# A change to a kernel

A Trainium2 kernel in Tile for eight cores. Each change is traced through the code before it is run; then its result is given, and at the end why.

## The inputs

From the reference program:

~~~python
D_MODEL = 1024
BATCH = 1
SEQ = 512
DEPTH = 1
CHUNK = 64
POOL_WINDOWS = (2, 4, 8, 16)
N_POOL_GROUPS = len(POOL_WINDOWS)
POOL_WIDTH = D_MODEL // 2
POOL_GROUP_DIM = POOL_WIDTH // N_POOL_GROUPS
SSM_HEAD_DIM = 64
SSM_WIDTH = 3 * D_MODEL // 2
SSM_HEADS = SSM_WIDTH // SSM_HEAD_DIM
SSM_GROUPS = 4
SSM_STATE = 128
CONV_WIDTH = 4
MIX_WIDTH = POOL_WIDTH + SSM_WIDTH
CONV_CHANNELS = SSM_WIDTH + 2 * SSM_GROUPS * SSM_STATE
IN_PROJ_WIDTH = POOL_WIDTH + SSM_WIDTH + CONV_CHANNELS + SSM_HEADS
D_FF = 2816
FFN_RES_WEIGHT = 0.5
N_SUBLAYERS = 3
NORM_EPS = 1e-5
kernel_name = "hybrid_pool_ssd_macaron_adaln_block"
_first_inputs = setup_float32
~~~

The reference program's inputs, by name, type and shape, before any split over the cores:

~~~text
x: bfloat16 [1, 512, 1024]
c: bfloat16 [1, 1024]
w_ada: bfloat16 [1, 1024, 9216]
b_ada: bfloat16 [1, 9216]
norm_g: bfloat16 [1, 3, 1024]
ffn1_in: bfloat16 [1, 1024, 5632]
ffn1_out: bfloat16 [1, 2816, 1024]
w_in: bfloat16 [1, 1024, 4632]
w_pool: bfloat16 [1, 4, 128, 128]
pool_scale: bfloat16 [1, 512]
conv_w: bfloat16 [1, 4, 2560]
conv_b: bfloat16 [1, 2560]
dt_bias: bfloat16 [1, 24]
a_log: bfloat16 [1, 24]
d_skip: bfloat16 [1, 24]
ssm_norm_g: bfloat16 [1, 1536]
w_out: bfloat16 [1, 2048, 1024]
ffn2_in: bfloat16 [1, 1024, 5632]
ffn2_out: bfloat16 [1, 2816, 1024]
final_g: bfloat16 [1024]
~~~

## The kernel

This version passes the check below. Parts that the changes do not touch are left out, as marked.

~~~python
import ml_dtypes
import numpy as np
import concourse.bass as bass
import concourse.tile as tile
from concourse import mybir
BF, F32 = mybir.dt.bfloat16, mybir.dt.float32
AF = mybir.ActivationFunctionType
ALU = mybir.AluOpType
AX = mybir.AxisListType
CORE8 = ("core_a", "core_b", "hbm")
GROUPS = [list(range(8))]
EPS = 1e-5
NH = 2
T = 256
J = 32
def input_shard_spec():
    return {
        "c": (None, CORE8),
        "w_ada": (None, CORE8, None),
        "ffn1_out": (None, CORE8, None),
        "ffn2_out": (None, CORE8, None),
        "w_pool": (None, ("core_a", "core_b"), None, "hbm"),
# ... lines 23 to 30 left out
    ident = np.eye(128, dtype=np.float32)
# ... lines 32 to 42 left out
        bands.append(np.concatenate([first, rest, prev], axis=1))
# ... lines 44 to 49 left out
def kernel(tc, ins, outs):
# ... lines 51 to 59 left out
    with ExitStack() as es:
        pool = es.enter_context(tc.sbuf_pool(name="sbuf", bufs=1))
        work = es.enter_context(tc.sbuf_pool(name="work", bufs=2))
        psum = es.enter_context(tc.psum_pool(name="psum", bufs=8))
        def pt(shape, dt, name):
            return pool.tile(shape, dt, name=name)
        def ps(dt=F32, cols=512):
            return psum.tile([128, cols], dt, name="ps", tag="ps")
        def bk(v):
            return v.unsqueeze(2).to_broadcast([128, 8, J])
        def bj(v):
            return v.unsqueeze(1).to_broadcast([128, 8, J])
        def b3(v, n):
            return v.unsqueeze(2).to_broadcast([128, 3, n])
        crow = pt([1, 128], BF, "crow")
        ADA_N = [16, 8, 24, 24]
        ADA_B = [0, 16, 24, 48]
        wa = [pt([128, 128 * n], BF, f"wa{i}") for i, n in enumerate(ADA_N)]
        x_sb = [pt([128, 2, 1024], BF, f"x{h}") for h in range(NH)]
        x_own = pt([64, 1024], BF, "x_own")
        rowsA = pt([104, 128], BF, "rowsA")
# ... lines 81 to 88 left out
        wtm = pt([128, 8, 387], BF, "wtm")
        wpool = pt([128, 64], BF, "wpool")
        wo = pt([128, 2, 1024], BF, "wo")
        w2, w2o = w1, w1o
        ident, upper, lower, ones, forbid = (tabs[:, a, :] for a in range(5))
        ada_r = [pt([128, 8, n], F32, f"ada_r{i}") for i, n in enumerate(ADA_N)]
        rs_r = [[pt([128, 8, T], BF, f"rs{s}{h}") for h in range(NH)] for s in range(2)] + [None]
        ag_r = [[pt([128, 8 * J, 8], BF, f"ag{s}{h}") for h in range(NH)] for s in range(2)]
        ss_r = [pt([128, 8, 2], F32, f"ss{h}") for h in range(NH)]
        LAST = [(0, 0, 32), (1, 0, 16), (1, 16, 16)]
        rs_r[2] = [pt([128, 8, 8 * n], BF, f"rs2{i}") for i, (_, _, n) in enumerate(LAST)]
        fin_r = [pt([4 * n, 8, 256], BF, f"fin{i}") for i, (_, _, n) in enumerate(LAST)]
        bufs = ada_r + sum(rs_r, []) + sum(ag_r, []) + ss_r + fin_r
        es.enter_context(tc.manual_schedule())
        cc = es.enter_context(tc.collective(replica_groups=GROUPS, shared_outs=[b[:] for b in bufs], sems=len(bufs)))
        sem_of = {id(b): s for b, s in zip(bufs, cc.sems)}
        def gather(dst, src, pattern="R p f -> S p R f", view=None):
            n = cc.remote_dma_broadcast_einops(dst[:] if view is None else view, src, remote_sem=sem_of[id(dst)], repeat=pattern)
            cc.wait_inc(sem_of[id(dst)], n, acquire=[dst[:]])
        def alltoall(dst, src):
            n = cc.remote_dma_broadcast_einops(dst[:], src, remote_sem=sem_of[id(dst)], rearrange="R p S f -> S p R f")
            cc.wait_inc(sem_of[id(dst)], n, acquire=[dst[:]])
        queue = []
        WINDOW = 4
        def sync_dep(inst, on, why):
            tc.add_manual_dep(inst.ins, on.ins.name, mybir.DependencyInfo(mybir.DependencyClass.Sync, mybir.DependencyReason.DATA), reason=why)
        def load(dst, src, behind=None, window=None):
            window = window or WINDOW
            i = nc.sync.dma_start(out=dst, in_=src)
            if behind is not None:
                sync_dep(i, behind, "load gate")
            elif len(queue) >= window:
                sync_dep(i, queue[-window], "load window")
            queue.append(i)
        w_ada = ins["w_ada"][0]
        def load_ada(i, parts, behind=None):
            n = 128 * ADA_N[i] // parts
            for q in range(parts):
                load(wa[i][:, q * n:q * n + n], w_ada[:, 128 * ADA_B[i] + q * n:128 * ADA_B[i] + q * n + n], behind)
                behind = None
        def load_x(h):
            load(x_sb[h][:], ins["x"][0, T * h:T * h + T, :].rearrange("(a p) d -> p a d", a=2))
        def load_ffn_in(dst, src, windows=(WINDOW,) * 8, pause=0, between=None):
            f = src[0].rearrange("(k p) (g f) -> p k g f", p=128, g=2)
            for i, (k, window) in enumerate(zip((0, 4, 1, 5, 2, 6, 3, 7), windows)):
                if between and i == pause:
                    between()
                load(dst[:, k, :].rearrange("p (g f) -> p g f", g=2), f[:, k, :, bass.ds(sp * 352, 352)], window=window)
        def load_ffn_out(dst, src):
            for k in range(2):
                load(dst[:, k, :], src[0, 128 * k:128 * k + 128, :])
            load(dst[0:96, 2, :], src[0, 256:352, :])
        wi = ins["w_in"][0].rearrange("(k p) f -> p k f", p=128)
        sg = sp // 2
        def load_w_in(dst, off, n, step):
            for k in range(0, 8, step):
                load(dst[:, k:k + step, :], wi[:, k:k + step, bass.ds(off, n)])
        def small_loads1():
            nc.gpsimd.dma_start(out=rowsA[0:72, :], in_=ins["b_ada"][0].rearrange("(m p) -> m p", p=128))
            nc.gpsimd.dma_start(out=rowsA[72:96, :], in_=ins["norm_g"][0].rearrange("s (m p) -> (s m) p", p=128))
            nc.gpsimd.dma_start(out=rowsA[96:104, :], in_=ins["final_g"].rearrange("(m p) -> m p", p=128))
            nc.gpsimd.dma_start(out=rowsB[20:21, :], in_=ins["ssm_norm_g"][:, 0:128])
            nc.gpsimd.dma_start(out=rowsB[21:22, 0:64], in_=ins["ssm_norm_g"][:, 128:192])
            nc.gpsimd.dma_start(out=rowsB[21:22, 64:128], in_=ins["pool_scale"][:, :])
        def small_loads2():
            cw, cb = ins["conv_w"][0], ins["conv_b"]
            xs0 = gp * 192
            bg = (gp // 2) * 128
            chan = [(xs0, 128), (xs0 + 128, 64), (bg + 1536, 128), (bg + 2048, 128)]
            for i, (o, n) in enumerate(chan):
                nc.gpsimd.dma_start(out=rowsB[4 * i:4 * i + 4, 0:n], in_=cw[:, bass.ds(o, n)])
                nc.gpsimd.dma_start(out=rowsB[16 + i:17 + i, 0:n], in_=cb[:, bass.ds(o, n)])
        def small_loads3():
            for i, nm in enumerate(("dt_bias", "a_log", "d_skip")):
                nc.gpsimd.dma_start(out=small[:, i, :], in_=ins[nm][:, :].to_broadcast([128, 3]))
            nc.gpsimd.dma_start(out=sel[:], in_=t_pair[bass.ds(gp, 1), :, :].rearrange("o p a -> (o p) a"))
            nc.gpsimd.dma_start(out=bands[:], in_=t_bands[bass.ds(gp // 2, 1), :, :].rearrange("o p (a b) -> (o p) a b", a=3))
# ... lines 166 to 176 left out
        WINDOW = 3
# ... lines 178 to 187 left out
        def late_loads(behind):
            wout = ins["w_out"][0]
            load(wo[:, 0, :], wout[bass.ds(sp * 192 + 512, 128), :], behind)
            load(wo[0:64, 1, :], wout[bass.ds(sp * 192 + 640, 64), :])
            load(wo[64:128, 1, :], wout[bass.ds(sp * 64, 64), :])
            load_ada(3, 3)
            load_ffn_in(w2, ins["ffn2_in"])
            load_ffn_out(w2o, ins["ffn2_out"])
        warm = pt([128, 512], BF, "warm")
        unit = pt([1, 1], BF, "unit")
        nc.vector.memset(unit[:], 1.0)
        nc.vector.memset(warm[:], 0.0)
        def spin(n):
            pw = psum.tile([128, 512], F32, name="ps", tag="ps")
            for _ in range(n):
                nc.tensor.matmul(pw[:, :], warm[:, 0:128], warm[:], start=True, stop=True)
        nc.scalar.preload_act_table(AF.Silu)
        csil = pt([128, 1], BF, "csil")
        spin(5)
        pc = psum.tile([128, 512], F32, name="ps", tag="ps")
        nc.tensor.matmul(pc[:, 0:1], crow[:, :], unit[:, :], start=True, stop=True)
        spin(3)
        modv = pt([128, 72], F32, "modv")
        gs = pt([128, 3, 8], F32, "gs")
        hgate = pt([128, 3, 8], F32, "hgate")
        cols = pt([128, 128], F32, "cols")
        def ada_send(i, copy=nc.scalar.copy):
            n = ADA_N[i]
            p = ps()
            for m in range(n):
                nc.tensor.matmul(p[:, m:m + 1], wa[i][:, m * 128:m * 128 + 128], csil[:], start=True, stop=True)
            part = work.tile([128, n], F32, name="part", tag=f"part{i}", bufs=1)
            copy(part[:], p[:, 0:n])
            gather(ada_r[i], part[:])
        def ada_recv(i):
            n, base = ADA_N[i], ADA_B[i]
            red = work.tile([128, n], F32, name="red", tag=f"red{i}", bufs=1)
            nc.vector.tensor_reduce(red[:], ada_r[i][:].rearrange("p r n -> p n r"), axis=AX.X, op=ALU.add)
            nc.vector.tensor_tensor(modv[:, base:base + n], red[:], cols[:, base:base + n], op=ALU.add)
        def shift(s, k):
            return modv[:, 24 * s + k:24 * s + k + 1]
        def make_gs(s):
            nc.vector.scalar_tensor_tensor(gs[:, s, :], modv[:, 24 * s + 8:24 * s + 16], 1.0, cols[:, 72 + 8 * s:80 + 8 * s], op0=ALU.add, op1=ALU.mult)
        def make_gate(s, f):
            nc.vector.tensor_scalar(hgate[:, s, :], modv[:, 24 * s + 16:24 * s + 24], f, None, op0=ALU.mult)
        def cols_a():
            p = ps(BF, 128)
            nc.tensor.transpose(p[:, 0:104], rowsA[:, :], ident[0:104, 0:104])
            nc.vector.tensor_copy(cols[:, 0:104], p[:, 0:104])
        def cols_b():
            p = ps(BF, 128)
            nc.tensor.transpose(p[:, 0:22], rowsB[:, :], ident[0:22, 0:22])
            nc.vector.tensor_copy(cols[:, 104:126], p[:, 0:22])
        def rsqrt_steps(src, count, n, res):
            v, y, e, r = (work.tile([128, n], F32, name=f"rs_{m}", tag=f"rs_{m}{n}") for m in "vyer")
            nc.vector.tensor_scalar(v[:], src, 64.0 / 9.0 / count, EPS * 64.0 / 9.0, op0=ALU.mult, op1=ALU.add)
            yield
            nc.vector.tensor_scalar(y[:].bitcast(mybir.dt.int32), v[:].bitcast(mybir.dt.int32), -0.5, 1597463007.0, op0=ALU.mult, op1=ALU.add)
            yield
            nc.vector.tensor_tensor(e[:], y[:], y[:], op=ALU.mult)
            yield
            nc.vector.tensor_tensor(e[:], e[:], v[:], op=ALU.mult)
            yield
            nc.vector.scalar_tensor_tensor(r[:], e[:], -10.0 / 3.0, e[:], op0=ALU.add, op1=ALU.mult)
            yield
            nc.vector.scalar_tensor_tensor(r[:], r[:], 5.0, y[:], op0=ALU.add, op1=ALU.mult)
            res.append(r)
        def rsqrt_of_mean(src, count, n):
            res = []
            for _ in rsqrt_steps(src, count, n, res):
                pass
            return res[0]
        hT1 = pt([128, 8, 2 * T], BF, "hT1")
        def norm1_pre(h):
            ssq = work.tile([128, 2], F32, name="ssq")
            xn = x_sb[h]
            junk = [hT1[:, 4 * a:4 * a + 4, T * h:T * h + T] for a in range(2)]
            xv = [xn[:, a, :].rearrange("p (k t) -> p k t", k=4) for a in range(2)]
            nc.scalar.activation(junk[0], xv[0], AF.Square, accum_out=ssq[:, 0:1])
            nc.vector.scalar_tensor_tensor(junk[1], xv[1], 1.0, xv[1], op0=ALU.mult, op1=ALU.mult, accum_out=ssq[:, 1:2])
            yield
            rstd = rsqrt_of_mean(ssq[:], 1024, 2)
            for a in range(2):
                yield
                nc.vector.tensor_scalar(xn[:, a, :], x_sb[h][:, a, :], rstd[:, a:a + 1], None, op0=ALU.mult)
        def norm1_t(h):
            xn = x_sb[h]
            banks = []
            for kk in range(2):
                p = psum.tile([128, 4, T], BF, name="ps", tag="ps")
                banks.append(p)
                for k4 in range(4):
                    k = 4 * kk + k4
                    for a in range(2):
                        nc.tensor.transpose(p[:, k4, a * 128:a * 128 + 128], xn[:, a, k * 128:k * 128 + 128], ident)
            return banks
        KORD = [0, 4, 1, 5, 2, 6, 3, 7]
        def norm1_evict(h, banks):
            for k in KORD:
                dst, src = hT1[:, k, T * h:T * h + T], banks[k // 4][:, k % 4, :]
                if k < 4:
                    nc.vector.tensor_scalar(dst, src, gs[:, 0, k:k + 1], shift(0, k), op0=ALU.mult, op1=ALU.add)
                else:
                    nc.scalar.activation(dst, src, AF.Identity, bias=shift(0, k), scale=gs[:, 0, k:k + 1])
                    yield
        MJ = [128, 128, 96]
        def swish_mul(u, j, pa, pb):
            m = MJ[j]
            sa = work.tile([128, T], F32, name="sa", bufs=3)
            nc.scalar.activation(sa[0:m, :], pa[0:m, 0:T], AF.Silu)
            nc.vector.tensor_tensor(u[0:m, j, :], sa[0:m, :], pb[0:m, 0:T], op=ALU.mult)
        def ffn_in_kouter(w, rhs, u):
            pa, pb = [ps() for _ in range(3)], [ps() for _ in range(3)]
            def mm(i, j):
                k = KORD[i]
                for dst, off in ((pa[j], 0), (pb[j], 352)):
                    nc.tensor.matmul(dst[0:MJ[j], 0:T], w[:, k, off + 128 * j:off + 128 * j + MJ[j]], rhs(k), start=i == 0, stop=i == 7)
            for i in range(6):
                for j in range(3):
                    mm(i, j)
                    yield
            for j in range(3):
                mm(6, j)
                mm(7, j)
                swish_mul(u, j, pa[j], pb[j])
                if j < 2:
                    yield
        def ffn_in(w, rhs, u):
            for j in range(3):
                m = MJ[j]
                pa, pb = ps(), ps()
                for dst, off in ((pa, 0), (pb, 352)):
                    for k in range(8):
                        nc.tensor.matmul(dst[0:m, 0:T], w[:, k, off + 128 * j:off + 128 * j + m], rhs(k), start=k == 0, stop=k == 7)
                        if k == 3:
                            yield
                    if off:
                        swish_mul(u, j, pa, pb)
                    yield
        def out_proj(s, h, ktiles, j0=0, nj=J):
            ys = work.tile([128, 8, 8, nj], BF, name="ys", tag=f"ys{nj}", bufs=2)
            nk = len(ktiles)
            for d0 in range(0, 8, 4):
                p = [ps() for _ in range(4)]
                def mm(d, i):
                    w, act = ktiles[i]
                    rhs = act.rearrange("p (s j) -> p s j", s=8)[:, :, j0:j0 + nj]
                    nc.tensor.matmul(p[d][:, 0:8 * nj], w[:, (d0 + d) * 128:(d0 + d) * 128 + 128], rhs, start=i == 0, stop=i == nk - 1)
                for i in range(nk - 1):
                    for d in range(4):
                        mm(d, i)
                for d in range(4):
                    mm(d, nk - 1)
                    dst, src, scale = ys[:, :, d0 + d, :], p[d][:, 0:8 * nj].rearrange("p (s j) -> p s j", s=8), hgate[:, s, d0 + d:d0 + d + 1]
                    if d % 2 == 0:
                        nc.vector.tensor_scalar(dst, src, scale, None, op0=ALU.mult)
                    else:
                        nc.scalar.activation(dst, src, AF.Copy, scale=scale)
                if d0 == 4:
                    alltoall(rs_r[s][h + (j0 > 0)], ys[:].rearrange("p s d j -> p s (d j)"))
                yield
        xT = [pt([128, 8, J], F32, f"xT{h}") for h in range(NH)]
        def own_xT():
            p = psum.tile([128, 8, 64], BF, name="ps", tag="ps")
            for k in range(8):
                nc.tensor.transpose(p[:, k, :], x_own[:, k * 128:k * 128 + 128], ident[0:64, 0:64])
            for h in range(NH):
                nc.vector.tensor_copy(xT[h][:], p[:, :, 32 * h:32 * h + 32])
        last_add = [None]
        def reduce_norm(src, x, nj, res, fine):
            p = ps()
            for r in range(8):
                nc.tensor.matmul(p[:, 0:8 * nj], ident, src[:, r, :], start=r == 0, stop=r == 7)
            last_add[0] = nc.vector.tensor_tensor(x, x, p[:, 0:8 * nj].rearrange("p (k j) -> p k j", k=8), op=ALU.add)
            sq = work.tile([128, 8, nj], BF, name="sq", tag=f"sq{nj}")
            nc.scalar.activation(sq[:], x, AF.Square)
            yield
            q = ps()
            for k in range(8):
                nc.tensor.matmul(q[:, 0:nj], ones, sq[:, k, :], start=k == 0, stop=k == 7)
            for _ in rsqrt_steps(q[:, 0:nj], 1024, nj, res):
                if fine:
                    yield
        def norm_gather(s, h, fine=False):
            res = []
            rn = reduce_norm(rs_r[s][h], xT[h][:], J, res, fine)
            next(rn)
            yield
            xg = work.tile([128, 8, J], F32, name="xg")
            nc.gpsimd.tensor_tensor(xg[:], xT[h][:], bk(gs[:, s + 1, :]), op=ALU.mult)
            yield from rn
            if fine:
                yield
            rstd = res[0]
            t1 = work.tile([128, 8, J], F32, name="t1")
            nc.vector.tensor_tensor(t1[:], xg[:], bj(rstd[:]), op=ALU.mult)
            if fine:
                yield
            hs = work.tile([128, J, 8], BF, name="hs", bufs=2)
            sh = modv[:, 24 * (s + 1):24 * (s + 1) + 8]
            nc.vector.tensor_tensor(hs[:].rearrange("p j k -> p k j"), t1[:], bk(sh), op=ALU.add)
            dst = ag_r[s][h]
            gather(dst, hs[:].rearrange("p j k -> p (j k)"), view=dst[:].rearrange("p (r j) k -> p r (j k)", r=8))
            yield
        conv_d = pt([128, 4, 4, 128], BF, "conv_d")
        smallf = pt([128, 3, 3], F32, "smallf")
# ... lines 394 to 396 left out
        CM = [(256, 128), (384, 64), (0, 128), (128, 128)]
# ... lines 398 to 404 left out
        neg_half = pt([128, 2], F32, "neg_half")
        yT = [pt([128, 2, T], BF, f"yT{h}") for h in range(NH)]
        def conv_diagonals(*which):
            for i in which:
                for tp in range(4):
                    nc.gpsimd.tensor_scalar(conv_d[:, i, tp, :], ident, cols[:, 104 + 4 * i + tp:105 + 4 * i + tp], 0.0, op0=ALU.mult, op1=ALU.add)
        def clear():
            nc.gpsimd.memset(dsk[:], 0.0)
            nc.gpsimd.memset(dsk_full[:], 0.0)
            nc.gpsimd.memset(neg_half[:], -0.5)
            for z in zf:
                nc.gpsimd.memset(z[:], 0.0)
            for i in range(4):
                nc.gpsimd.memset(cu[i][:, 0:3], 0.0)
        def mixer_consts():
            nc.vector.tensor_copy(smallf[:], small[:])
            for hd in range(3):
                q0 = 64 * (hd % 2)
                nc.vector.tensor_scalar(dsk[q0:q0 + 64, 64 * hd:64 * hd + 64], ident[q0:q0 + 64, q0:q0 + 64], smallf[q0:q0 + 64, 2, hd:hd + 1], 0.0, op0=ALU.mult, op1=ALU.add)
            for hd in range(2):
                q0 = 64 * hd
                nc.vector.tensor_scalar(dsk_full[q0:q0 + 64, q0:q0 + 64], ident[q0:q0 + 64, q0:q0 + 64], smallf[q0:q0 + 64, 2, hd:hd + 1], 0.0, op0=ALU.mult, op1=ALU.add)
        zf = [pt([128, 4 * (8 * n + 1)], BF, f"zf{i}") for i, (_, _, n) in enumerate(LAST)]
        keep = {0: {}, 1: {}}
        def mix_tm(h):
            hh = ag_r[0][h]
            dtr = keep[h]["dtr"] = work.tile([128, 2, 3], F32, name="dtr")
            for c in range(2):
                p = ps()
                for k in range(8):
                    nc.tensor.matmul(p[:, 0:323], hh[:, 128 * c:128 * c + 128, k], wtm[:, k, 0:323], start=k == 0, stop=k == 7)
                nc.vector.tensor_tensor(dtr[:, c, :], p[:, 128:131], smallf[:, 0, :], op=ALU.add)
                keep[h]["zcopy"] = nc.vector.tensor_copy(zu[:, 2 * h + c, :], p[:, 0:323])
                yield
        def exp_table():
            nc.scalar.preload_act_table_set("natural_log_exp_and_others")
        def make_negA():
            nc.scalar.activation(negA[:], smallf[:, 1, :], AF.Exp)
            nc.vector.tensor_scalar(negA[:], negA[:], -1.0, None, op0=ALU.mult)
        def mix_dt(h):
            d2 = keep[h]["dtr"][:].rearrange("p c h -> p (c h)")
            ab = work.tile([128, 6], F32, name="ab")
            nc.vector.scalar_tensor_tensor(ab[:], d2, -1.0, d2, op0=ALU.mult, op1=ALU.min)
            nc.scalar.activation(ab[:], ab[:], AF.Exp)
            nc.scalar.activation(ab[:], ab[:], AF.Ln, bias=1.0)
            yield
            dtv = work.tile([128, 6], F32, name="dtv")
            nc.vector.scalar_tensor_tensor(dtv[:], d2, 0.0, ab[:], op0=ALU.max, op1=ALU.add)
            av = work.tile([128, 2, 3], F32, name="av")
            nc.vector.tensor_tensor(av[:], dtv[:].rearrange("p (c h) -> p c h", c=2), negA[:].unsqueeze(1).to_broadcast([128, 2, 3]), op=ALU.mult)
            hl = work.tile([128, 2, 6], BF, name="hl")
            a6 = av[:].rearrange("p c h -> p (c h)")
            nc.vector.tensor_copy(hl[:, 0, :], a6)
            nc.vector.tensor_tensor(hl[:, 1, :], a6, hl[:, 0, :], op=ALU.subtract)
            yield
            eseg = work.tile([128, 2, 3, 128], BF, name="eseg")
            ee = work.tile([128, 3, 2, 3], F32, name="ee")
            keep[h].update(dtv=dtv, ee=ee, eseg=eseg)
            q = ps()
            for m, mat in enumerate((upper, lower, ones)):
                for l in range(2):
                    nc.tensor.matmul(q[:, 6 * m:6 * m + 6], mat, hl[:, l, :], start=l == 0, stop=l == 1)
            ncs = work.tile([128, 6], F32, name="ncs")
            nc.vector.tensor_scalar(ncs[:], q[:, 0:6], -1.0, None, op0=ALU.mult)
            for c in range(2):
                p = ps()
                nc.tensor.matmul(p[:, 0:384], ident, forbid.unsqueeze(1).to_broadcast([128, 3, 128]), start=True, stop=False, skip_group_check=True)
                for hd in range(3):
                    for l in range(2):
                        nc.tensor.matmul(p[:, 128 * hd:128 * hd + 128], hl[:, l, 3 * c + hd:3 * c + hd + 1].to_broadcast([128, 128]), upper, start=False, stop=hd == 2 and l == 1, skip_group_check=True)
                for hd in range(3):
                    nc.scalar.activation(eseg[:, c, hd, :], p[:, 128 * hd:128 * hd + 128], AF.Exp, bias=ncs[:, 3 * c + hd:3 * c + hd + 1])
            nc.scalar.activation(ee[:].rearrange("p a c h -> p (a c h)"), q[:, 0:18], AF.Exp)
        def mix_cm(h, order):
            hh = ag_r[0][h]
            qs = {}
            def mm(i):
                o, n = CM[i]
                p = ps()
                for k in range(8):
                    nc.tensor.matmul(p[0:n, 0:T], wcm[:, k, o:o + n], hh[:, :, k], start=k == 0, stop=k == 7)
                nc.vector.tensor_copy(cu[i][0:n, 3 + T * h:3 + T * h + T], p[0:n, 0:T])
            def conv(i):
                n = CM[i][1]
                qs[i] = ps()
                q = qs[i][0:n, 0:T]
                for tp in range(4):
                    nc.tensor.matmul(q, conv_d[0:n, i, tp, 0:n], cu[i][0:n, T * h + tp:T * h + tp + T], start=tp == 0, stop=tp == 3)
            keep[h]["qs"] = qs
            for what, i in ((o[0], int(o[1])) for o in order.split()):
                (mm if what == "m" else conv)(i)
                yield
        def silu_table():
            nc.scalar.preload_act_table(AF.Silu)
        def silu(h, *which):
            qs = keep[h]["qs"]
            for i in which:
                n = CM[i][1]
                nc.scalar.activation(cx[i][0:n, T * h:T * h + T], qs[i][0:n, 0:T], AF.Silu, bias=cols[0:n, 120 + i:121 + i])
        def gates(h):
            nc.scalar.activation(gz[:, 2 * h:2 * h + 2, :], zu[:, 2 * h:2 * h + 2, 131:323], AF.Silu)
        def pool_branch(h):
            pp = ps()
            for c in range(2):
                ch = 2 * h + c
                nc.tensor.matmul(pp[:, 128 * c:128 * c + 128], zu[:, ch, 0:128], bands[:, 0 if ch == 0 else 1, :], start=True, stop=ch == 0)
                if ch > 0:
                    nc.tensor.matmul(pp[:, 128 * c:128 * c + 128], zu[:, ch - 1, 0:128], bands[:, 2, :], start=False, stop=True)
            pl = work.tile([128, T], BF, name="pl")
            nc.scalar.copy(pl[:], pp[:, 0:T])
            yield
            pm = ps()
            nc.tensor.matmul(pm[64:128, 0:T], wpool[:], pl[:], start=True, stop=True)
            nc.vector.tensor_scalar(yT[h][64:128, 1, :], pm[64:128, 0:T], cols[64:128, 125:126], None, op0=ALU.mult)
        def ssd(h):
            dtv, ee, eseg = (keep[h][n] for n in ("dtv", "ee", "eseg"))
            ssq = work.tile([128, 2], F32, name="yssq")
            y2 = keep[h]["y2"] = work.tile([128, 2, 192], F32, name="y2")
            toks = [slice(128 * ch, 128 * ch + 128) for ch in (2 * h, 2 * h + 1)]
            mTs, xds, bts, xdds, yos = {}, {}, {}, {}, {}
            def heads(t):
                return t.rearrange("p (h q) -> p h q", h=3)
            def previous(c):
                po = ps()
                nc.tensor.matmul(po[:, 0:192], cx[3][:, toks[c]], st_b[:, 2 * h + c, :], start=True, stop=True)
                yos[c] = work.tile([128, 3, 64], BF, name="yo")
                nc.vector.tensor_tensor(yos[c][:], heads(po[:, 0:192]), b3(ee[:, 0, c, :], 64), op=ALU.mult)
            def decayed(c):
                nc.gpsimd.tensor_tensor(heads(st_d[:, c, :]), heads(st_f[:]), b3(ee[:, 2, c, :], 64), op=ALU.mult)
            for c in range(2):
                p = ps()
                nc.tensor.matmul(p[:, 0:128], cx[2][:, toks[c]], cx[3][:, toks[c]], start=True, stop=True)
                sm = work.tile([128, 128], BF, name="sm")
                nc.scalar.copy(sm[:], p[:, 0:128])
                mTs[c] = work.tile([128, 3, 128], BF, name="mT")
                nc.vector.tensor_tensor(mTs[c][:], eseg[:, c, :, :], sm[:].unsqueeze(1).to_broadcast([128, 3, 128]), op=ALU.mult)
            for c in range(2):
                if 2 * h + c < 3:
                    pbt = psum.tile([128, 128], BF, name="ps", tag="ps")
                    nc.tensor.transpose(pbt[:], cx[2][:, toks[c]], ident)
                    bts[c] = work.tile([128, 128], BF, name="bt")
# ... lines 546 to 550 left out
            for c in range(2):
                px = psum.tile([128, 192], BF, name="ps", tag="ps")
                nc.tensor.transpose(px[:, 0:128], cx[0][:, toks[c]], ident)
                nc.tensor.transpose(px[:, 128:192], cx[1][0:64, toks[c]], ident[0:64, 0:64])
                xds[c] = work.tile([128, 3, 64], BF, name="xd")
                nc.vector.tensor_tensor(xds[c][:], heads(px[:, 0:192]), b3(dtv[:, 3 * c:3 * c + 3], 64), op=ALU.mult)
                if 2 * h + c < 3:
                    xdds[c] = work.tile([128, 3, 64], BF, name="xdd")
                    nc.gpsimd.tensor_tensor(xdds[c][:], xds[c][:], b3(ee[:, 1, c, :], 64), op=ALU.mult)
            yield
            for c in range(2):
# ... lines 562 to 581 left out
                junk = work.tile([128, 192], BF, name="junky")
# ... lines 583 to 590 left out
        def group_norm(h):
            ms = work.tile([128, 2], F32, name="msy")
            for c in range(2):
                tmp = work.tile([128, 8], F32, name="tmp")
                nc.vector.scalar_tensor_tensor(tmp[:], ss_r[h][:, :, c], 1.0 / 384, sel[:], op0=ALU.mult, op1=ALU.mult, accum_out=ms[:, c:c + 1])
            rstd = work.tile([128, 2], F32, name="rstdy")
            nc.vector.tensor_scalar(ms[:], ms[:], EPS, None, op0=ALU.add)
            nc.gpsimd.tensor_tensor(rstd[:], ms[:], neg_half[:], op=ALU.pow)
            y2 = keep[h]["y2"]
            y3 = work.tile([128, 2, 192], BF, name="y3")
            for c in range(2):
                nc.vector.tensor_scalar(y3[:, c, :], y2[:, c, :], rstd[:, c:c + 1], None, op0=ALU.mult)
            yield
            p, q = (psum.tile([128, T], BF, name="ps", tag="ps") for _ in range(2))
            for c in range(2):
                nc.tensor.transpose(q[0:64, 128 * c:128 * c + 128], y3[:, c, 128:192], ident)
                nc.tensor.transpose(p[:, 128 * c:128 * c + 128], y3[:, c, 0:128], ident)
            nc.vector.tensor_scalar(yT[h][0:64, 1, :], q[0:64, :], cols[0:64, 125:126], None, op0=ALU.mult)
            if h == 0:
                nc.vector.tensor_scalar(yT[h][:, 0, :], p[:], cols[:, 124:125], None, op0=ALU.mult)
            else:
                nc.scalar.activation(yT[h][:, 0, :], p[:], AF.Copy, scale=cols[:, 124:125])
            yield
        def final(i, fine=False):
            h, j0, nj = LAST[i]
            res = []
            x = xT[h][:, :, j0:j0 + nj]
            rn = reduce_norm(rs_r[2][i], x, nj, res, fine)
            next(rn)
            xg = work.tile([128, 8, nj], F32, name="xg", tag=f"xg{nj}")
            nc.gpsimd.tensor_tensor(xg[:], x, cols[:, 96:104].unsqueeze(2).to_broadcast([128, 8, nj]), op=ALU.mult)
            yield
            yield from rn
            if fine:
                yield
            z = zf[i][:].rearrange("p (c x) -> p c x", c=4)[:, :, 0:8 * nj].rearrange("p c (k j e) -> p c k j e", k=2, e=4)[:, :, :, :, 0]
            nc.vector.tensor_tensor(z, xg[:].rearrange("p (c k) j -> p c k j", c=4), res[0][:].unsqueeze(1).unsqueeze(1).to_broadcast([128, 4, 2, nj]), op=ALU.mult)
            yield
            p = ps()
            n = 4 * nj
            for k in range(2):
                for c in range(4):
                    nc.tensor.matmul(p[0:n, 128 * k:128 * k + 128], zf[i][:, (2 * c + k) * n:(2 * c + k) * n + n], ident, start=c == 0, stop=c == 3)
            ot = work.tile([n, 256], BF, name="ot", tag=f"ot{nj}", bufs=2)
            nc.vector.tensor_copy(ot[:], p[0:n, 0:256])
            gather(fin_r[i], ot[:])
            yield
            rows = out[0, T * h:T * h + T, :].rearrange("t d -> (t d)").rearrange("(r x f) -> x r f", r=8, f=256)
            o = nc.sync.dma_start(out=rows[4 * j0:4 * j0 + n], in_=fin_r[i][:])
            if i == 0:
                sync_dep(o, last_add[0], "behind the last exchange")
        def ffn_kt(w, u):
            return [(w[:, 0, :], u[:, 0, :]), (w[:, 1, :], u[:, 1, :]), (w[0:96, 2, :], u[0:96, 2, :])]
        def mix_kt(h):
            return [(wo[:, 1, :], yT[h][:, 1, :]), (wo[:, 0, :], yT[h][:, 0, :])]
        def new_u():
            return work.tile([128, 3, T], BF, name="u", bufs=2)
        def step(g, n=1):
            for _ in range(n):
                next(g, None)
        def run(g):
            for _ in g:
                pass
# ... lines 654 to 683 left out
        run(norm1_evict(1, norm1_t(1)))
        run(g)
        g = ffn_in_kouter(w1, lambda k: hT1[:, k, T:2 * T], u1)
        x00 = norm_gather(0, 0, True)
        step(g, 6)
        ada_send(2)
        cols_b()
# ... lines 691 to 693 left out
        step(g, 2)
        step(x00)
        ada_recv(2)
        make_gs(1)
        make_gate(1, 1.0)
        step(g, 6)
        step(x00, 6)
        step(g, 2)
        step(x00)
        run(g)
        run(x00)
        conv_diagonals(2, 3)
        exp_table()
        make_negA()
        run(out_proj(0, 1, ffn_kt(w1o, u1)))
        conv_diagonals(0, 1)
        tm0, dt0, cm0, pb0, x01 = mix_tm(0), mix_dt(0), mix_cm(0, "m2 m3 c2 m0 c3 m1 c0 c1"), pool_branch(0), norm_gather(0, 1, True)
        run(tm0)
        late_loads(keep[0]["zcopy"])
        step(dt0)
        step(cm0)
        step(dt0)
        step(x01)
        run(dt0)
        silu_table()
        step(cm0)
        step(x01, 8)
        run(x01)
        step(cm0, 2)
        silu(0, 2)
        step(cm0, 2)
        silu(0, 3)
        s0, tm1, cm1, pb1, gn0 = ssd(0), mix_tm(1), mix_cm(1, "m2 m3 c2 c3 m0 m1 c0 c1"), pool_branch(1), group_norm(0)
        step(s0)
        step(cm0)
        silu(0, 0)
        run(cm0)
        silu(0, 1)
        step(pb0)
        gates(0)
        exp_table()
# ... lines 735 to 756 left out
        ada_recv(3)
        make_gs(2)
        make_gate(2, 0.5)
        s1, x10, gn1 = ssd(1), norm_gather(1, 0, True), group_norm(1)
        step(cm1)
        step(s1)
        step(cm1, 2)
        silu(1, 0)
        step(pb1)
        run(pb1)
        step(x10)
        run(cm1)
        silu(1, 1)
        gates(1)
        step(x10, 3)
        step(s1)
        run(x10)
        run(s1)
        spin(6)
        step(gn1)
        v0, v1 = new_u(), new_u()
        g = ffn_in(w2, lambda k: ag_r[1][0][:, :, k], v0)
        x11 = norm_gather(1, 1)
        step(g, 3)
        step(gn1)
        run(gn1)
        step(g)
        run(out_proj(1, 1, mix_kt(1)))
        step(g, 4)
        step(x11)
        step(g, 2)
        step(x11)
        run(g)
        run(out_proj(2, 0, ffn_kt(w2o, v0)))
        g = ffn_in(w2, lambda k: ag_r[1][1][:, :, k], v1)
        f0, f1, f2 = final(0), final(1, True), final(2, True)
        step(g, 6)
        step(f0)
        step(g, 2)
        step(f0)
        run(g)
        step(f0)
        run(out_proj(2, 1, ffn_kt(w2o, v1), 0, 16))
        run(out_proj(2, 1, ffn_kt(w2o, v1), 16, 16))
        spin(6)
        step(f1)
        step(f2)
        run(f0)
        for _ in range(8):
            step(f1)
            step(f2)
        step(f1)
        spin(1)
        step(f2)
        run(f1)
        run(f2)
~~~

## The check

Each version is built for the chip and then run in the instruction-level simulator with its race detector on. The run must end, and the outputs must be finite and agree with the reference within bounds. A version can fail by a data race, a semaphore race, a deadlock, NaN or inf, wrong values, a read of memory that it has not written, or a refusal by the build. The simulator fills memory that was never written with NaN and refuses most reads of bytes that still belong to an earlier tile. Tile gives a tile its slot at its first write; tiles of one tag take their slots in the order in which the code first writes them, while other ready work may be reordered; a deadlock over slots is found when the kernel is built.

## Change 1, to the kernel above

~~~diff
--- before.py
+++ after.py
@@ -89,6 +89,7 @@
         wtm = pt([128, 8, 387], BF, "wtm")
         wpool = pt([128, 64], BF, "wpool")
         wo = pt([128, 2, 1024], BF, "wo")
+        bias2 = pt([128, 6], F32, "bias2")
         w2, w2o = w1, w1o
         ident, upper, lower, ones, forbid = (tabs[:, a, :] for a in range(5))
         ada_r = [pt([128, 8, n], F32, f"ada_r{i}") for i, n in enumerate(ADA_N)]
@@ -98,7 +99,8 @@
         LAST = [(0, 0, 32), (1, 0, 16), (1, 16, 16)]
         rs_r[2] = [pt([128, 8, 8 * n], BF, f"rs2{i}") for i, (_, _, n) in enumerate(LAST)]
         fin_r = [pt([4 * n, 8, 256], BF, f"fin{i}") for i, (_, _, n) in enumerate(LAST)]
-        bufs = ada_r + sum(rs_r, []) + sum(ag_r, []) + ss_r + fin_r
+        rr = [pt([128, 8, J], F32, f"rr{h}") for h in range(NH)]
+        bufs = rr + ada_r + sum(rs_r, []) + sum(ag_r, []) + ss_r + fin_r
         es.enter_context(tc.manual_schedule())
         cc = es.enter_context(tc.collective(replica_groups=GROUPS, shared_outs=[b[:] for b in bufs], sems=len(bufs)))
         sem_of = {id(b): s for b, s in zip(bufs, cc.sems)}
@@ -195,7 +197,11 @@
             load_ffn_out(w2o, ins["ffn2_out"])
         warm = pt([128, 512], BF, "warm")
         unit = pt([1, 1], BF, "unit")
+        eps_hl = pt([1, 2, J], BF, "eps_hl")
         nc.vector.memset(unit[:], 1.0)
+        eps_hi = float(ml_dtypes.bfloat16(1024 * EPS))
+        nc.vector.memset(eps_hl[:, 0, :], eps_hi)
+        nc.vector.memset(eps_hl[:, 1, :], 1024 * EPS - eps_hi)
         nc.vector.memset(warm[:], 0.0)
         def spin(n):
             pw = psum.tile([128, 512], F32, name="ps", tag="ps")
@@ -233,30 +239,24 @@
         def cols_a():
             p = ps(BF, 128)
             nc.tensor.transpose(p[:, 0:104], rowsA[:, :], ident[0:104, 0:104])
-            nc.vector.tensor_copy(cols[:, 0:104], p[:, 0:104])
+            nc.vector.tensor_copy(cols[:, 0:72], p[:, 0:72])
+            nc.vector.tensor_scalar(cols[:, 72:104], p[:, 72:104], 12.0, None, op0=ALU.mult)
         def cols_b():
             p = ps(BF, 128)
             nc.tensor.transpose(p[:, 0:22], rowsB[:, :], ident[0:22, 0:22])
             nc.vector.tensor_copy(cols[:, 104:126], p[:, 0:22])
-        def rsqrt_steps(src, count, n, res):
-            v, y, e, r = (work.tile([128, n], F32, name=f"rs_{m}", tag=f"rs_{m}{n}") for m in "vyer")
-            nc.vector.tensor_scalar(v[:], src, 64.0 / 9.0 / count, EPS * 64.0 / 9.0, op0=ALU.mult, op1=ALU.add)
-            yield
-            nc.vector.tensor_scalar(y[:].bitcast(mybir.dt.int32), v[:].bitcast(mybir.dt.int32), -0.5, 1597463007.0, op0=ALU.mult, op1=ALU.add)
+        def rsqrt_steps(v, m, n, res):
+            y, e, r = (work.tile([m, n], F32, name=f"rs_{a}", tag=f"rs_{a}{m}_{n}") for a in "yer")
+            nc.vector.tensor_scalar(y[:].bitcast(mybir.dt.int32), v.bitcast(mybir.dt.int32), -0.5, 1597463007.0, op0=ALU.mult, op1=ALU.add)
             yield
             nc.vector.tensor_tensor(e[:], y[:], y[:], op=ALU.mult)
             yield
-            nc.vector.tensor_tensor(e[:], e[:], v[:], op=ALU.mult)
+            nc.vector.tensor_tensor(e[:], e[:], v, op=ALU.mult)
             yield
             nc.vector.scalar_tensor_tensor(r[:], e[:], -10.0 / 3.0, e[:], op0=ALU.add, op1=ALU.mult)
             yield
             nc.vector.scalar_tensor_tensor(r[:], r[:], 5.0, y[:], op0=ALU.add, op1=ALU.mult)
             res.append(r)
-        def rsqrt_of_mean(src, count, n):
-            res = []
-            for _ in rsqrt_steps(src, count, n, res):
-                pass
-            return res[0]
         hT1 = pt([128, 8, 2 * T], BF, "hT1")
         def norm1_pre(h):
             ssq = work.tile([128, 2], F32, name="ssq")
@@ -266,7 +266,11 @@
             nc.scalar.activation(junk[0], xv[0], AF.Square, accum_out=ssq[:, 0:1])
             nc.vector.scalar_tensor_tensor(junk[1], xv[1], 1.0, xv[1], op0=ALU.mult, op1=ALU.mult, accum_out=ssq[:, 1:2])
             yield
-            rstd = rsqrt_of_mean(ssq[:], 1024, 2)
+            nc.vector.tensor_scalar(ssq[:], ssq[:], 1024 * EPS, None, op0=ALU.add)
+            res = []
+            for _ in rsqrt_steps(ssq[:], 128, 2, res):
+                pass
+            rstd = res[0]
             for a in range(2):
                 yield
                 nc.vector.tensor_scalar(xn[:, a, :], x_sb[h][:, a, :], rstd[:, a:a + 1], None, op0=ALU.mult)
@@ -312,18 +316,35 @@
                 swish_mul(u, j, pa[j], pb[j])
                 if j < 2:
                     yield
-        def ffn_in(w, rhs, u):
+        def ffn_in(w, rhs, u, rinv, bias):
             for j in range(3):
                 m = MJ[j]
-                pa, pb = ps(), ps()
-                for dst, off in ((pa, 0), (pb, 352)):
+                ab = []
+                for off in (0, 352):
+                    p = ps()
                     for k in range(8):
-                        nc.tensor.matmul(dst[0:m, 0:T], w[:, k, off + 128 * j:off + 128 * j + m], rhs(k), start=k == 0, stop=k == 7)
+                        nc.tensor.matmul(p[0:m, 0:T], w[:, k, off + 128 * j:off + 128 * j + m], rhs(k), start=k == 0, stop=k == 7)
                         if k == 3:
                             yield
-                    if off:
-                        swish_mul(u, j, pa, pb)
+                    t = work.tile([128, T], F32, name="t_ab", bufs=4)
+                    nc.vector.tensor_tensor(t[0:m, :], p[0:m, 0:T], rinv[0:m, :], op=ALU.mult)
+                    ab.append(t)
+                    if off == 0:
+                        sa = work.tile([128, T], F32, name="sa", bufs=3)
+                        nc.scalar.activation(sa[0:m, :], t[0:m, :], AF.Silu, bias=bias[0:m, 2 * j:2 * j + 1])
+                    else:
+                        nc.vector.scalar_tensor_tensor(u[0:m, j, :], t[0:m, :], bias[0:m, 2 * j + 1:2 * j + 2], sa[0:m, :], op0=ALU.add, op1=ALU.mult)
                     yield
+        def shift_bias():
+            sh = work.tile([128, 8], BF, name="sh")
+            nc.vector.tensor_copy(sh[:], modv[:, 48:56])
+            p = ps()
+            for j in range(3):
+                m = MJ[j]
+                for g in range(2):
+                    for k in range(8):
+                        nc.tensor.matmul(p[0:m, 2 * j + g:2 * j + g + 1], w2[:, k, 352 * g + 128 * j:352 * g + 128 * j + m], sh[:, k:k + 1], start=k == 0, stop=k == 7)
+            nc.vector.tensor_copy(bias2[:], p[:, 0:6])
         def out_proj(s, h, ktiles, j0=0, nj=J):
             ys = work.tile([128, 8, 8, nj], BF, name="ys", tag=f"ys{nj}", bufs=2)
             nk = len(ktiles)
@@ -354,40 +375,51 @@
             for h in range(NH):
                 nc.vector.tensor_copy(xT[h][:], p[:, :, 32 * h:32 * h + 32])
         last_add = [None]
-        def reduce_norm(src, x, nj, res, fine):
+        def reduce_add(src, x, nj):
             p = ps()
             for r in range(8):
                 nc.tensor.matmul(p[:, 0:8 * nj], ident, src[:, r, :], start=r == 0, stop=r == 7)
             last_add[0] = nc.vector.tensor_tensor(x, x, p[:, 0:8 * nj].rearrange("p (k j) -> p k j", k=8), op=ALU.add)
             sq = work.tile([128, 8, nj], BF, name="sq", tag=f"sq{nj}")
             nc.scalar.activation(sq[:], x, AF.Square)
-            yield
+            return sq
+        def sum_squares(sq, nj):
             q = ps()
+            for l in range(2):
+                nc.tensor.matmul(q[:, 0:nj], ones[0:1, :], eps_hl[:, l, 0:nj], start=l == 0, stop=False)
             for k in range(8):
-                nc.tensor.matmul(q[:, 0:nj], ones, sq[:, k, :], start=k == 0, stop=k == 7)
-            for _ in rsqrt_steps(q[:, 0:nj], 1024, nj, res):
-                if fine:
-                    yield
-        def norm_gather(s, h, fine=False):
+                nc.tensor.matmul(q[:, 0:nj], ones, sq[:, k, :], start=False, stop=k == 7)
+            return q
+        def norm_gather(h):
             res = []
-            rn = reduce_norm(rs_r[s][h], xT[h][:], J, res, fine)
-            next(rn)
+            sq = reduce_add(rs_r[0][h], xT[h][:], J)
             yield
             xg = work.tile([128, 8, J], F32, name="xg")
-            nc.gpsimd.tensor_tensor(xg[:], xT[h][:], bk(gs[:, s + 1, :]), op=ALU.mult)
-            yield from rn
-            if fine:
+            nc.gpsimd.tensor_tensor(xg[:], xT[h][:], bk(gs[:, 1, :]), op=ALU.mult)
+            q = sum_squares(sq, J)
+            for _ in rsqrt_steps(q[:, 0:J], 128, J, res):
                 yield
-            rstd = res[0]
+            yield
             t1 = work.tile([128, 8, J], F32, name="t1")
-            nc.vector.tensor_tensor(t1[:], xg[:], bj(rstd[:]), op=ALU.mult)
-            if fine:
+            nc.vector.tensor_tensor(t1[:], xg[:], bj(res[0][:]), op=ALU.mult)
+            yield
+            hs = work.tile([128, J, 8], BF, name="hs", bufs=2)
+            nc.vector.tensor_tensor(hs[:].rearrange("p j k -> p k j"), t1[:], bk(modv[:, 24:32]), op=ALU.add)
+            gather_tokens(ag_r[0][h], hs)
+            yield
+        def gather_tokens(dst, hs):
+            gather(dst, hs[:].rearrange("p j k -> p (j k)"), view=dst[:].rearrange("p (r j) k -> p r (j k)", r=8))
+        def scaled_gather(h):
+            res = []
+            sq = reduce_add(rs_r[1][h], xT[h][:], J)
+            hs = work.tile([128, J, 8], BF, name="hs", bufs=2)
+            nc.vector.tensor_tensor(hs[:].rearrange("p j k -> p k j"), xT[h][:], bk(gs[:, 2, :]), op=ALU.mult)
+            gather_tokens(ag_r[1][h], hs)
+            yield
+            q = sum_squares(sq, J)
+            for _ in rsqrt_steps(q[:, 0:J], 128, J, res):
                 yield
-            hs = work.tile([128, J, 8], BF, name="hs", bufs=2)
-            sh = modv[:, 24 * (s + 1):24 * (s + 1) + 8]
-            nc.vector.tensor_tensor(hs[:].rearrange("p j k -> p k j"), t1[:], bk(sh), op=ALU.add)
-            dst = ag_r[s][h]
-            gather(dst, hs[:].rearrange("p j k -> p (j k)"), view=dst[:].rearrange("p (r j) k -> p r (j k)", r=8))
+            gather(rr[h], res[0][:])
             yield
         conv_d = pt([128, 4, 4, 128], BF, "conv_d")
         smallf = pt([128, 3, 3], F32, "smallf")
@@ -611,28 +643,28 @@
             else:
                 nc.scalar.activation(yT[h][:, 0, :], p[:], AF.Copy, scale=cols[:, 124:125])
             yield
-        def final(i, fine=False):
+        def final(i):
             h, j0, nj = LAST[i]
+            n = 4 * nj
             res = []
             x = xT[h][:, :, j0:j0 + nj]
-            rn = reduce_norm(rs_r[2][i], x, nj, res, fine)
-            next(rn)
-            xg = work.tile([128, 8, nj], F32, name="xg", tag=f"xg{nj}")
-            nc.gpsimd.tensor_tensor(xg[:], x, cols[:, 96:104].unsqueeze(2).to_broadcast([128, 8, nj]), op=ALU.mult)
-            yield
-            yield from rn
-            if fine:
-                yield
+            sq = reduce_add(rs_r[2][i], x, nj)
             z = zf[i][:].rearrange("p (c x) -> p c x", c=4)[:, :, 0:8 * nj].rearrange("p c (k j e) -> p c k j e", k=2, e=4)[:, :, :, :, 0]
-            nc.vector.tensor_tensor(z, xg[:].rearrange("p (c k) j -> p c k j", c=4), res[0][:].unsqueeze(1).unsqueeze(1).to_broadcast([128, 4, 2, nj]), op=ALU.mult)
-            yield
+            nc.vector.tensor_tensor(z, x.rearrange("p (c k) j -> p c k j", c=4), cols[:, 96:104].rearrange("p (c k) -> p c k", c=4).unsqueeze(3).to_broadcast([128, 4, 2, nj]), op=ALU.mult)
+            yield
+            q = ps()
+            for l in range(2):
+                nc.tensor.matmul(q[0:n, 0:1], ones[0:1, 0:n], eps_hl[:, l, 0:1], start=l == 0, stop=False)
+            for k in range(8):
+                nc.tensor.matmul(q[0:n, 0:1], sq[:, k, :].unsqueeze(2).to_broadcast([128, nj, 4]), ones[:, 0:1], start=False, stop=k == 7)
             p = ps()
-            n = 4 * nj
             for k in range(2):
                 for c in range(4):
                     nc.tensor.matmul(p[0:n, 128 * k:128 * k + 128], zf[i][:, (2 * c + k) * n:(2 * c + k) * n + n], ident, start=c == 0, stop=c == 3)
+            for _ in rsqrt_steps(q[0:n, 0:1], n, 1, res):
+                yield
             ot = work.tile([n, 256], BF, name="ot", tag=f"ot{nj}", bufs=2)
-            nc.vector.tensor_copy(ot[:], p[0:n, 0:256])
+            nc.vector.tensor_scalar(ot[:], p[0:n, 0:256], res[0][:], None, op0=ALU.mult)
             gather(fin_r[i], ot[:])
             yield
             rows = out[0, T * h:T * h + T, :].rearrange("t d -> (t d)").rearrange("(r x f) -> x r f", r=8, f=256)
@@ -684,7 +716,7 @@
         run(norm1_evict(1, norm1_t(1)))
         run(g)
         g = ffn_in_kouter(w1, lambda k: hT1[:, k, T:2 * T], u1)
-        x00 = norm_gather(0, 0, True)
+        x00 = norm_gather(0)
         step(g, 6)
         ada_send(2)
         cols_b()
@@ -697,7 +729,7 @@
         make_gs(1)
         make_gate(1, 1.0)
         step(g, 6)
-        step(x00, 6)
+        step(x00, 5)
         step(g, 2)
         step(x00)
         run(g)
@@ -707,7 +739,7 @@
         make_negA()
         run(out_proj(0, 1, ffn_kt(w1o, u1)))
         conv_diagonals(0, 1)
-        tm0, dt0, cm0, pb0, x01 = mix_tm(0), mix_dt(0), mix_cm(0, "m2 m3 c2 m0 c3 m1 c0 c1"), pool_branch(0), norm_gather(0, 1, True)
+        tm0, dt0, cm0, pb0, x01 = mix_tm(0), mix_dt(0), mix_cm(0, "m2 m3 c2 m0 c3 m1 c0 c1"), pool_branch(0), norm_gather(1)
         run(tm0)
         late_loads(keep[0]["zcopy"])
         step(dt0)
@@ -717,7 +749,7 @@
         run(dt0)
         silu_table()
         step(cm0)
-        step(x01, 8)
+        step(x01, 7)
         run(x01)
         step(cm0, 2)
         silu(0, 2)
@@ -757,7 +789,7 @@
         ada_recv(3)
         make_gs(2)
         make_gate(2, 0.5)
-        s1, x10, gn1 = ssd(1), norm_gather(1, 0, True), group_norm(1)
+        s1, x10, gn1 = ssd(1), scaled_gather(0), group_norm(1)
         step(cm1)
         step(s1)
         step(cm1, 2)
@@ -768,45 +800,44 @@
         run(cm1)
         silu(1, 1)
         gates(1)
-        step(x10, 3)
+        step(s1)
+        step(x10, 2)
         step(s1)
         run(x10)
         run(s1)
-        spin(6)
+        shift_bias()
+        spin(4)
+        v0, v1 = new_u(), new_u()
+        g = ffn_in(w2, lambda k: ag_r[1][0][:, :, k], v0, rr[0][:].rearrange("p r j -> p (r j)"), bias2)
+        x11 = scaled_gather(1)
+        step(g)
         step(gn1)
-        v0, v1 = new_u(), new_u()
-        g = ffn_in(w2, lambda k: ag_r[1][0][:, :, k], v0)
-        x11 = norm_gather(1, 1)
-        step(g, 3)
+        step(g)
         step(gn1)
         run(gn1)
         step(g)
         run(out_proj(1, 1, mix_kt(1)))
-        step(g, 4)
+        step(g, 7)
         step(x11)
-        step(g, 2)
-        step(x11)
+        step(g)
+        run(x11)
         run(g)
         run(out_proj(2, 0, ffn_kt(w2o, v0)))
-        g = ffn_in(w2, lambda k: ag_r[1][1][:, :, k], v1)
-        f0, f1, f2 = final(0), final(1, True), final(2, True)
-        step(g, 6)
+        g = ffn_in(w2, lambda k: ag_r[1][1][:, :, k], v1, rr[1][:].rearrange("p r j -> p (r j)"), bias2)
+        f0, f1, f2 = final(0), final(1), final(2)
+        step(g, 7)
         step(f0)
-        step(g, 2)
-        step(f0)
+        step(g)
+        step(f0, 6)
         run(g)
-        step(f0)
         run(out_proj(2, 1, ffn_kt(w2o, v1), 0, 16))
         run(out_proj(2, 1, ffn_kt(w2o, v1), 16, 16))
         spin(6)
         step(f1)
         step(f2)
         run(f0)
-        for _ in range(8):
+        for _ in range(6):
             step(f1)
             step(f2)
-        step(f1)
-        spin(1)
-        step(f2)
         run(f1)
         run(f2)
~~~

### Trace

1. The hunks in order.
 - New tile `bias2` [128,6] F32. New `rr` (two [128,8,32] F32) put first in `bufs`, so 22 buffers and 22 semaphores instead of 20.
 - `eps_hl` [1,2,32] BF, two memsets.
 - `cols_a`: columns 72:104 are scaled by 12.
 - `rsqrt_steps` takes a finished `v` (SBUF or PSUM) and uses tags `rs_{y,e,r}{m}_{n}`. `rsqrt_of_mean` is gone, and `norm1_pre` adds 1024·EPS itself.
 - `ffn_in` scales each PSUM result by `rinv`, adds a bias, and uses tag `t_ab` with 4 bufs.
 - New `shift_bias`: one "ps" tile, 48 matmuls, one copy into `bias2`.
 - `reduce_norm` is split into `reduce_add` and `sum_squares`. `norm_gather` is now only for s=0; `scaled_gather` serves s=1.
 - `final` scales after the transpose matmuls, through q [n,1].
 - Step counts in the driver change.

2. Scaling of the norm. Does the factor 12 fit? The polynomial gives y(e² − 10e/3 + 5), which is 8/3·y at e=1. With v = sum + 1024·EPS this is (8/3)/32 = 1/12 of the wanted value. Columns 72:96 hold `norm_g` and 96:104 hold `final_g`, both now ×12, and `gs` is a product with columns 72+8s. `ada_recv` reads only 0:72, so the shift and gate stay unscaled. The values agree.

3. The epsilon through the PE. `eps_hl` is written in both halves by memset before use. `ones[0:1, :]` with K=1 adds eps_hi and then the remainder, start only at l=0, and the eight square matmuls run with start=False. That is one group in one bank. The first two matmuls share a row tile and all of them go in TensorE issue order; the PSUM page of the Trainium skill says PSUM writes land in issue order. The sum is complete at k=7.

4. `v` in PSUM. `y` reads `q[:, 0:32]` bitcast to int32, a same-size cast. `e*v` has one SBUF input and one PSUM input, so VectorE's limit of one PSUM tensor holds. In `norm1_pre`, `ssq` is SBUF and updated in place. Legal.

5. `norm_gather` and `scaled_gather`. The yields of `norm_gather` are 1 + 4 + 1 + 1 + 1 = 8. For `x00`, step 1 comes before `make_gs(1)`, and `step(x00, 5)` first reads `gs[:, 1, :]` after it. `scaled_gather(0)` reads `gs[:, 2, :]`, and `make_gs(2)` precedes its creation. `hs` has no rstd; the rstd goes out separately as `gather(rr[h], res[0][:])`, [128,32] into [128,8,32], the same pattern as `ada_r`. Every partition of the ones matmul gives the same sum, so row p of `rr` is valid for any output channel. The order (r j) of `rr` is that of `ag_r`. Each `rr` has its own semaphore and one gather.

6. `ffn_in`. Column t of `p` is W·hs for token t. Multiplying by `rinv[0:m, :]` and adding W·shift gives the original pre-activation. Silu takes the bias from column 2j, and the multiply takes it from 2j+1. Yields are 4 per j, 12 in all, as before. `rr[0]` is gathered in `run(x10)` before g starts. For `rr[1]`, `run(x11)` precedes the second g. `sa` is written in the off=0 trip and read in the off=352 trip of the same j. No mismatch.

7. `shift_bias`, the trips. `sh` is a bf16 copy of `modv[:, 48:56]`, written by `ada_recv(3)` (base 48, 24 columns). The matmul output is `p[0:m, 2 * j + g:2 * j + g + 1]` with `m = MJ[j]`.
 - j=0: m=128, columns 0 and 1, partitions 0..127.
 - j=1: m=128, columns 2 and 3, partitions 0..127.
 - j=2: m=96, columns 4 and 5, partitions 0..95.

 Does a later `start` spoil an earlier column? Each column's group ends at k=7 before the next begins, and a start clears bits, not data. No harm there.

8. Who writes `p[96:128, 4:6]` before it is read? The copy is `nc.vector.tensor_copy(bias2[:], p[:, 0:6])`, all 128 partitions by 6 columns. Nothing in `shift_bias` writes partitions 96..127 of columns 4 and 5: `MJ[2]` is 96, exactly three quadrants, and no memset precedes. `p = ps()` takes one of the 8 slots of tag "ps", all in use since the early part of the kernel; `spin` alone writes whole banks of 128×512. Those 32×2 fp32 words thus belong to an earlier tile of the slot, and the check refuses such a read. A slot whose word was never written would give NaN there, equally an unwritten read. `ffn_in` later uses only `bias[0:m, ...]` with m=96 for j=2, so the values would be harmless, but the read itself takes place. The printed passing code limits such reads: `swish_mul` uses `pa[0:m, 0:T]` and `mix_cm` uses `p[0:n, 0:T]`.

9. `final`. z has stride 8nj+1 over c; the stationary slice at (2c+k)·4nj puts token j, part c on row 4j+c. The new q uses `sq[:, k, :].unsqueeze(2).to_broadcast([128, nj, 4])`, row 4j+e, so `res[0]` [n,1] matches row by row. The stationary operand has two free dims with a step of 0; the printed code already uses a step-0 stationary with one free dim (`hl[...]`), and the Trainium skill does not say how a builder checks two. It is a small residual risk. z's operands have the same dims as before.

10. Steps of `f0`. Yields are 1 + 4 + 1 = 6. `step(f0)` then `step(f0, 6)` makes seven calls, so the output DMA is issued then, and `last_add[0]` is f0's own add. That dependency is already met. The later `run(f0)` does nothing. It alters timing only, since `fin_r[0]` is acquired before the DMA.

11. PSUM slots. `x00` beside `ffn_in_kouter`: 6 tiles plus q is 7, within 8. `f1` and `f2` together hold q and p each, 4. x10's q is open across one `step(s1)`; the ssd lines there are partly left out, so the count there is not formed. Tags `rs_*64_1` and `sq16` have two tiles and two bufs.

12. Weighing. The arithmetic, the token order, the semaphores and the printed slot counts hold. The one firm fault is step 8: on every schedule, the copy in `shift_bias` reads `p[96:128, 4:6]`, which no instruction of that tile writes. It comes before the tail's other new accesses in `ffn_in` and `final`. The forecast is a refused read of another tile's bytes in that copy. The broadcast stationary operand of step 9 is only a possible refusal and ranks below it.

Verdict before the run: it reads memory that it has not written, or goes out of bounds (chance of passing: 7 in 100).

### Result

The version was refused by the build.

~~~text
AssertionError: matmul: the stationary operand (lhsT) lowers to [[256, 128], [1, 32], [0, 4]], which must be a [K, M] pattern with exactly one free dimension (got 3 dims including the partition dim); slice or rearrange lhsT so its free dims merge (the compiler back end: "RHS AP can only have one free dimension")
~~~

## Trying a fix

Step 9 names the operand: in `final(0)`, `sq[:, k, :].unsqueeze(2).to_broadcast([128, nj, 4])` gives free dims [1, 32] and [0, 4], where one is allowed. The repeated squares can lie contiguously; `hT1`, dead by then, has room. Step 8's unwritten `p[96:128, 4:6]` needs narrower copies.

~~~diff
--- before.py
+++ after.py
@@ -345,5 +345,6 @@
                     for k in range(8):
                         nc.tensor.matmul(p[0:m, 2 * j + g:2 * j + g + 1], w2[:, k, 352 * g + 128 * j:352 * g + 128 * j + m], sh[:, k:k + 1], start=k == 0, stop=k == 7)
-            nc.vector.tensor_copy(bias2[:], p[:, 0:6])
+            nc.vector.tensor_copy(bias2[:, 0:4], p[:, 0:4])
+            nc.vector.tensor_copy(bias2[0:96, 4:6], p[0:96, 4:6])
         def out_proj(s, h, ktiles, j0=0, nj=J):
             ys = work.tile([128, 8, 8, nj], BF, name="ys", tag=f"ys{nj}", bufs=2)
@@ -652,4 +653,6 @@
             z = zf[i][:].rearrange("p (c x) -> p c x", c=4)[:, :, 0:8 * nj].rearrange("p c (k j e) -> p c k j e", k=2, e=4)[:, :, :, :, 0]
             nc.vector.tensor_tensor(z, x.rearrange("p (c k) j -> p c k j", c=4), cols[:, 96:104].rearrange("p (c k) -> p c k", c=4).unsqueeze(3).to_broadcast([128, 4, 2, nj]), op=ALU.mult)
+            c0 = 128 * h + 4 * j0
+            nc.vector.tensor_copy(hT1[:, :, c0:c0 + n].rearrange("p k (j e) -> p k j e", e=4), sq[:].unsqueeze(3).to_broadcast([128, 8, nj, 4]))
             yield
             q = ps()
@@ -657,5 +660,5 @@
                 nc.tensor.matmul(q[0:n, 0:1], ones[0:1, 0:n], eps_hl[:, l, 0:1], start=l == 0, stop=False)
             for k in range(8):
-                nc.tensor.matmul(q[0:n, 0:1], sq[:, k, :].unsqueeze(2).to_broadcast([128, nj, 4]), ones[:, 0:1], start=False, stop=k == 7)
+                nc.tensor.matmul(q[0:n, 0:1], hT1[:, k, c0:c0 + n], ones[:, 0:1], start=False, stop=k == 7)
             p = ps()
             for k in range(2):
~~~

Each stationary slice of `hT1` is now one contiguous run of n columns, in the row order 4j+e that the transposed z uses. The three finals take columns 0 to 127, 128 to 191 and 192 to 255, so nothing overlaps and no space is added. The bias copies read only written words. The remaining risk is a fault in the left-out lines or a space total that the early refusal hid. Chance of passing: 77 in 100.

The patched version was refused by the build.

~~~text
ValueError: Not enough space for pool "work" with 47.3125 kb per partition, max_allocated=0 in MemoryType.SB. There was 45.03125 kb per partition left
Pool allocated at kernel.py:62
~~~

### A second try, on top of the first

The first fault is gone: the stationary operand is no longer refused, and this space fault, hidden by it, now shows. That patch added no tile. Pool `work` asks for 47.3125 kb per partition and 45.03125 kb are left, so 2.28125 kb are missing. The change set this off from both sides. In `pool` it added `rr`, two tiles of 1 kb, besides `bias2` and `eps_hl`. In `work` it added `t_ab`, [128, 256] F32 in 4 buffers, 4 kb, more than it freed with `xg` of `final` and the `v` tiles. A repair has to free at least 2.28125 kb without moving data that is still live. `xg` and `t1` of `norm_gather` hold 2 kb each, yet `run(x00)` ends before `x01` starts, so one buffer each will do. `t_ab` has two tiles per j; three buffers suffice. That frees 3 kb.

~~~diff
--- before.py
+++ after.py
@@ -327,5 +327,5 @@
                         if k == 3:
                             yield
-                    t = work.tile([128, T], F32, name="t_ab", bufs=4)
+                    t = work.tile([128, T], F32, name="t_ab", bufs=3)
                     nc.vector.tensor_tensor(t[0:m, :], p[0:m, 0:T], rinv[0:m, :], op=ALU.mult)
                     ab.append(t)
@@ -396,5 +396,5 @@
             sq = reduce_add(rs_r[0][h], xT[h][:], J)
             yield
-            xg = work.tile([128, 8, J], F32, name="xg")
+            xg = work.tile([128, 8, J], F32, name="xg", bufs=1)
             nc.gpsimd.tensor_tensor(xg[:], xT[h][:], bk(gs[:, 1, :]), op=ALU.mult)
             q = sum_squares(sq, J)
@@ -402,5 +402,5 @@
                 yield
             yield
-            t1 = work.tile([128, 8, J], F32, name="t1")
+            t1 = work.tile([128, 8, J], F32, name="t1", bufs=1)
             nc.vector.tensor_tensor(t1[:], xg[:], bj(res[0][:]), op=ALU.mult)
             yield
~~~

Pool `work` falls from 47.3125 to 44.3125 kb against 45.03125 kb, which leaves 0.71875 kb. The fewer buffers bring no slot deadlock: each earlier tile has its last reader earlier in code order, the Silu for `t_ab` and the VectorE multiply and add for `xg` and `t1`. What remains is a fault that only the simulator shows, such as a PSUM slot around the left-out part of `ssd`, or wrong values. Chance of passing: 83 in 100.

The patched version passed the check.

The run confirms that the one-free-dimension operand and the space total pass together; the patched version was not run on a chip. It cures both faults and keeps the change. It gives up double buffering of `xg` and `t1` and one `t_ab` buffer, and it adds a VectorE copy per `final`. Try 2's forecast calls "the Silu" the last reader of `t_ab`; for `off == 352` it is `scalar_tensor_tensor`. No run tested the split bias copy alone.

## Why change 1 failed

The message gives the rule: lhsT must be a [K, M] pattern with exactly one free dimension, and a unit-step run followed by a repeat does not merge into one. Before the change, the squares were summed in `reduce_norm` with `ones` as lhsT, which obeys it. The second rule is space: a pool asks per partition for the sum over its tags of bufs times the largest tile, and what the pools before it leave must hold that.

On a chip. The build refuses this version, so no program exists and nothing reaches a chip.

The trace in hindsight. Step 9 quoted the guilty operand and counted "two free dims with a step of 0". Only the inner dimension has step 0; the outer has step 1. It then set the operand beside `hl[...]`, which has one free dimension, and left the difference as a "small residual risk". Writing the [step, count] list out would have shown that it cannot merge.

Step 12 ranked step 8 first, although an operand refused at build precedes any simulated read. Step 8's own finding, the copy of partitions 96 to 127 of columns 4 and 5, never came to a simulated run. The patched version lacks that read, and whether it alone would have failed is not known.

Step 11 counted PSUM slots, and no step added up the SBUF that `rr` and `t_ab` bring against what the dropped tiles free.

To carry over. When a change broadcasts a matmul's stationary operand, write out its [step, count] list and check that everything after the partition dimension merges into one; a step-1 run followed by a step-0 repeat does not. When it also adds tiles, add up each pool's bytes per partition, buffers included.
